# A change to a kernel

A Trainium2 kernel in Tile. Each change is traced through the code before it is run; then its result is given, and at the end why.

## The inputs

From the reference program:

~~~python
D_MODEL = 1024
BATCH = 1
SEQ = 1024
DEPTH = 2
N_MIXERS = 2
N_META = 16
POOL_WINDOWS = (2, 4, 8, 16)
N_POOL_GROUPS = len(POOL_WINDOWS)
POOL_GC = D_MODEL // N_POOL_GROUPS
HEAD_DIM = 64
N_HEADS = D_MODEL // (2 * HEAD_DIM)
V_DIM = 2 * HEAD_DIM
Q_BLOCK = 128
N_BUCKETS = 32
MAX_DISTANCE = 128
D_FF = ((8 * D_MODEL + 3 * 256 - 1) // (3 * 256)) * 256
N_POOL_LAYERS = (DEPTH + 1) // 2
N_ATTN_LAYERS = DEPTH // 2
RMS_EPS = 1e-6
NEG_INF = -1e30
kernel_name = "hybrid_pool_diffattn_swiglu"
_drawn_inputs = setup_inputs
def setup_inputs(seed: int = 0) -> dict:
    key = jax.random.key(seed)
    ks = jax.random.split(key, 20)
    f32 = jnp.float32
    nrm = lambda k, s, sc: jax.random.normal(k, s, f32) * sc
    D, F = D_MODEL, D_FF
    return {
        "x": nrm(ks[0], (BATCH, SEQ, D), 1.0),
        "meta_tokens": nrm(ks[1], (N_META, D), 1.0),
        "rel_bias": nrm(ks[2], (N_BUCKETS, N_HEADS), 0.5),
        "mix_norm_g": 1.0 + nrm(ks[3], (DEPTH, D), 0.05),
        "ffn_norm_g": 1.0 + nrm(ks[4], (DEPTH, D), 0.05),
        "pool_w": nrm(ks[5], (N_POOL_LAYERS, N_POOL_GROUPS, POOL_GC, POOL_GC), POOL_GC ** -0.5),
        "pool_scale": 1.0 + nrm(ks[6], (N_POOL_LAYERS, D), 0.1),
        "attn_w_qkv": nrm(ks[7], (N_ATTN_LAYERS, D, 3 * D), D ** -0.5),
        "attn_w_o": nrm(ks[8], (N_ATTN_LAYERS, D, D), D ** -0.5),
        "lambda_q1": nrm(ks[9], (N_ATTN_LAYERS, HEAD_DIM), 0.1),
        "lambda_k1": nrm(ks[10], (N_ATTN_LAYERS, HEAD_DIM), 0.1),
        "lambda_q2": nrm(ks[11], (N_ATTN_LAYERS, HEAD_DIM), 0.1),
        "lambda_k2": nrm(ks[12], (N_ATTN_LAYERS, HEAD_DIM), 0.1),
        "subln_g": 1.0 + nrm(ks[13], (N_ATTN_LAYERS, V_DIM), 0.05),
        "ffn_w_gate": nrm(ks[14], (DEPTH, D, F), D ** -0.5),
        "ffn_w_up": nrm(ks[15], (DEPTH, D, F), D ** -0.5),
        "ffn_w_down": nrm(ks[16], (DEPTH, F, D), F ** -0.5),
        "final_norm_g": 1.0 + nrm(ks[17], (D,), 0.05),
    }
def setup_inputs(seed=0):
    import zlib
    import numpy as np
    out = dict(_drawn_inputs(seed))
    spreads = {}
    factors = {}
    for name, (base, spread) in spreads.items():
        noise = np.random.default_rng([zlib.crc32(name.encode()), seed]).standard_normal(out[name].shape)
        drawn = base * np.exp(spread * noise) if base else spread * noise
        out[name] = __import__('jax').numpy.asarray(drawn.astype(out[name].dtype))
    for name, factor in factors.items():
        out[name] = (out[name] * factor).astype(out[name].dtype)
    return out
~~~

## The kernel

This version passes the check below. Parts that the changes do not touch are left out, as marked.

~~~python
import math
from contextlib import ExitStack, nullcontext
import numpy as np
import concourse.bass as bass
import concourse.tile as tile
from concourse import mybir
F32 = mybir.dt.float32
F32R = mybir.dt.float32r
AF = mybir.ActivationFunctionType
ALU = mybir.AluOpType
AX = mybir.AxisListType
P = 128
D = 1024
KT = D // P
N_META = 16
SEQ = 1024
L = SEQ + N_META
# ... lines 18 to 20 left out
HD = 64
WC = (348, 348, 344)
C0 = (0, 348, 696)
NCH = 3
WMAX = 348
# ... lines 26 to 32 left out
FINLAG = (0, 14, 7)
LASTPOOL = 3
PAIRS = {1: 0, 3: 2, 5: 4, 7: 6}
OUTS = ({0: 0, 2: 1, 4: 3, 6: 5, 7: 7}, PAIRS, PAIRS)
JOB = 6
NPRE = 3
EARLY = 4
HALF = 512
OFF1 = {1: 0, 2: 512, 0: 768}
W1 = {1: 512, 2: 256, 0: 256}
NT = 6
NRING = 5
PLAN = [1, 0, 1, 2, 1, 0, 2, 13]
PLANB = [4, 3, 2, 6, 0, 3, 2, 1]
PLAN6 = [1, 5, 1, 2, 1, 13, 1, 1]
PLAN6B = [3, 2, 0, 4, 0, 0, 3, 3]
PLAN7 = [3, 4, 1, 1, 0, 2, 10, 0]
PLAN7B = [8, 1, 4, 7, 0, 9, 1, 3]
KB = 116
NKB = 9
NBUCK = 32
MAXDIST = 128
EPS = 1e-6
NEG = -1e30
LAMBDA_INIT = 0.8 - 0.6 * math.exp(-0.3 * 1)
BW = 240
NU = BW + P - 1
VCOLS = {"mix0": 0, "ffn0": 8, "mix1": 16, "ffn1": 24, "fin": 32, "pscale": 40, "subg": 48}
PACE = {1: (1, 0.75, 1, 1, 0.7), 2: (4, 1, 1, 1.5, 0.7)}
ORD = {getattr(mybir.EngineType, n) for n in ("PE","Activation","DVE","Pool",)}
def kblocks(n):
    return [(b, min(KB, L - b * KB)) for b in range(-(-n // KB))]
def drain(*gens):
    gens = list(gens)
    while gens:
        for g in list(gens):
            if next(g, gens) is gens:
                gens.remove(g)
def fill(gen, n):
    for _ in range(n):
        next(gen, None)
def weave(main, side):
    debt = 0.0
    for lead in side:
        debt += lead or 0.0
        while debt >= 1.0:
            next(main, None)
            debt -= 1.0
def seq(*gens):
    for g in gens:
        yield from g
class Trunk:
    def __init__(self, ctx, tc, ap):
        self.ctx, self.tc, self.nc, self.ap = ctx, tc, tc.nc, ap
        nc = self.nc
        self.const = ctx.enter_context(tc.tile_pool(name="const", bufs=1))
        self.xnp = ctx.enter_context(tc.tile_pool(name="xnp", bufs=6))
# ... lines 90 to 96 stand in the diff
        c = self.const
        self.ident = c.tile([P, P], F32, name="ident")
        self.ones = c.tile([P, P], F32, name="ones")
        self.vec = c.tile([P, 49], F32, name="vec")
        self.eps = c.tile([P, 1], F32, name="eps")
        self.flip = c.tile([P, P], F32, name="flip")
        nc.vector.memset(self.ones, 1.0)
        nc.vector.memset(self.eps, EPS)
        self.hs = None
        self.pre = {0: {"w": {}}}
    def gcol(self, nm, k):
        o = VCOLS[nm] + k
        return self.vec[:, o : o + 1]
    def psb(self, nm):
        return self.psB.tile([P, 512], F32, tag="b", name=nm)
    def psa(self, nm):
        return self.psA.tile([P, 2, 512], F32, tag="a", name=nm)
    def slot(self, i, dt, nm):
        return self.keep.tile([P, 3 * WMAX], dt, tag=f"d{i}", name=nm)
    def small(self, dt, nm):
        return self.keep.tile([P, WMAX], dt, tag="ah", bufs=7, name=nm)
    def fetch_w(self, src, pool, nm, tag, raw=None):
        if raw is None:
            raw = self.wp.tile([P, D], F32, tag="raw", bufs=2, name=f"raw_{nm}")
        self.nc.sync.dma_start(raw, src)
        return raw, pool, nm, tag
    def split_w(self, raw, pool, nm, tag, eng=None, pieces=1):
        nc = self.nc
        eng = eng or nc.vector
        if pool is self.keep:
            wh, wl = (self.slot(2 * self.nd + i, F32R, f"{nm}_{s}")[:, :D] for i, s in enumerate("hl"))
            self.nd = (self.nd + 1) % 4
        else:
            wh = pool.tile([P, D], F32R, tag=f"{tag}h", name=f"{nm}_h")
            wl = pool.tile([P, D], F32R, tag=f"{tag}l", name=f"{nm}_l")
        nc.scalar.copy(wh, raw)
        step = D // pieces
        for o in range(0, D, step):
            sl = slice(o, o + step)
            eng.tensor_tensor(wl[:, sl], raw[:, sl], wh[:, sl].bitcast(F32), op=ALU.subtract)
        return wh, wl
    def load_w(self, src, pool, nm, tag, eng=None, pieces=1):
        return self.split_w(*self.fetch_w(src, pool, nm, tag), eng, pieces)
    def mm3(self, out, w, x, first, last, skip=False):
        nc = self.nc
        wh, wl = w
        xh, xl = x
        nc.tensor.matmul(out, wh, xh, start=first, stop=False, skip_group_check=skip)
        nc.tensor.matmul(out, wh, xl, start=False, stop=False, skip_group_check=skip)
        nc.tensor.matmul(out, wl, xh, start=False, stop=last, skip_group_check=skip)
# ... lines 147 to 153 stand in the diff
        late = []
        for k in range(KT):
            if ys:
                next(ys)
# ... lines 158 to 167 stand in the diff
                terms.append(sq)
            elif k:
                eng = nc.vector if (ys and k > LASTPOOL) or (w > WMAX and k % 2) else nc.gpsimd
                def add(eng=eng, acc=acc, x=(acc if n else prev), sq=sq):
                    eng.tensor_tensor(acc[:, :w], x[:, :w], sq[:, :w], op=ALU.add)
                if ys and eng is nc.vector:
                    late.append(add)
                else:
                    add()
                n = 1
            else:
                n = 0
            prev = sq
        for _ in range(lag):
            yield
        if ys:
# ... lines 184 to 190 stand in the diff
    def rstd_tail(self, out, terms, w, nm, wide=False, ps=None):
        nc = self.nc
        acc = terms[0]
        if wide:
            pair = self.psa(f"msr_{nm}")
# ... lines 196 to 209 stand in the diff
                src = st[:n, 2, c0:c1]
                nc.vector.tensor_reduce(src, ps[:n, : nt * ncol].rearrange("p (i j) -> p j i", j=ncol)[:, c0:c1, :], op=ALU.add, axis=AX.X)
            nc.scalar.activation(st[:n, 0, c0:c1], src, AF.Sqrt, bias=self.eps[:n], scale=1.0 / D)
            nc.vector.reciprocal(st[:n, 1, c0:c1], st[:n, 0, c0:c1])
        yield
# ... lines 215 to 220 stand in the diff
        out = {}
        drain(self.rstd_gen(out, h, a, b, nm, lag))
        return out[nm]
    def norm_gen(self, out, h, c, a, b, g, nm, lag=9, npool=3, acc=None, wide=False, ps=None):
        nc = self.nc
        w = b - a
        o = {}
        yield from self.rstd_gen(o, h, a, b, nm, lag, wide) if acc is None else self.rstd_tail(o, acc, w, nm, wide, ps)
        r = o[nm]
        yield
        xh = self.xnp.tile([P, KT, XW], F32R, tag="xx", name=f"xh_{nm}")
        xl = self.xnp.tile([P, KT, XW], F32R, tag="xx", name=f"xl_{nm}")
        for k in range(KT):
            t = self.tp.tile([P, WMAX], F32, tag="xt", bufs=3, name=f"xt_{nm}_{k}")
            nc.vector.scalar_tensor_tensor(t[:, :w], h[:, k, a:b], self.gcol(g, k), r[:, :w], op0=ALU.mult, op1=ALU.mult)
            nc.scalar.copy(xh[:, k, a:b], t[:, :w])
            eng = nc.gpsimd if (k % 2 == 1 and k // 2 < npool) else nc.vector
            eng.tensor_tensor(xl[:, k, a:b], t[:, :w], xh[:, k, a:b].bitcast(F32), op=ALU.subtract)
            yield
        out[c] = (xh, xl)
    def norm_split(self, h, c, a, b, g, nm, lag=9, npool=3):
        out = {}
        drain(self.norm_gen(out, h, c, a, b, g, nm, lag, npool))
        return out[c]
    def new_h(self, nm, cs=range(NCH)):
        pools = (self.keep, self.keep, self.hp2)
        return [pools[c].tile([P, KT, WMAX], F32, tag=f"h{c}", name=f"h{c}_{nm}") for c in cs]
    def open_ffn_pools(self, ctx):
        tc = self.tc
        self.fp = ctx.enter_context(tc.tile_pool(name="fp", bufs=7, reuse_waits="tile"))
        self.tp = ctx.enter_context(tc.tile_pool(name="tp", bufs=2, reuse_waits="tile"))
        self.hp2 = ctx.enter_context(tc.tile_pool(name="hp2", bufs=1, reuse_waits="tile"))
    def band_setup(self, mx, raw):
        nc = self.nc
        zero = self.tp.tile([P, WMAX], F32, tag="xt", bufs=3, name="zero")[:, :ZPAD]
        self.bt = mx.tile([P, ZPAD + 4 * (BANDW + ZPAD)], F32R, name="bt")
        self.bdl = mx.tile([P, 4, HALO], F32R, name="bdl")
        nc.vector.memset(zero, 0.0)
        nc.vector.tensor_copy(self.bt[:, :ZPAD], zero)
        body = self.bt[:, ZPAD:].rearrange("p (g n) -> p g n", g=4)
        for g in range(4):
            nc.vector.tensor_copy(body[:, g, BANDW:], zero)
        for j in range(2):
            g = slice(2 * j, 2 * j + 2)
            nc.vector.tensor_copy(body[:, g, :BANDW], raw[j][:, : 2 * BANDW].rearrange("p (g n) -> p g n", g=2))
        self.bt0 = []
        for g in range(4):
            d = raw[g // 2][:, 2 * BANDW + (g % 2) * HALO : 2 * BANDW + (g % 2) * HALO + HALO]
            nm = f"bt0_{g}"
            t = self.fp.tile([P, WMAX], F32R, tag="al", name=nm) if g % 2 else self.small(F32R, nm)
            nc.gpsimd.tensor_copy(t[:, HALO:256], body[:, g, HALO:256].bitcast(F32))
            nc.gpsimd.tensor_copy(t[:, :HALO], d)
            nc.gpsimd.tensor_tensor(self.bdl[:, g, :], d, t[:, :HALO].bitcast(F32), op=ALU.subtract)
            self.bt0.append(t)
    def tok_tile(self, c):
        n = WC[c] + (HALO if c else 0)
        return self.xnp.tile([P, 3, D], F32, tag="xx", name=f"tr_{c}"), [min(P, n - P * j) for j in range(3)]
    def tok_load(self, c, tok, order=(0, 1, 2)):
        nc, ap = self.nc, self.ap
        lead = HALO if c else 0
        xl, rows = tok
        for j in order:
            r = rows[j]
            t0 = C0[c] - lead + P * j
            nc.sync.dma_start(xl[:r, j, :], ap["xtok"][t0 : t0 + r])
        return xl, rows
    def tok_tools(self, c, raw, rows):
# ... lines 288 to 290 left out
        st = [self.tp.tile([P, 3], F32, tag="tst", bufs=6, name=f"tst_{c}_{j}") for j in range(3)]
        def stat(j):
            r = rows[j]
# ... lines 294 to 296 left out
        def hi(j, eng):
            r = rows[j]
# ... lines 299 to 302 left out
            else:
                eng.tensor_scalar(xh[:r, j, :], src, rs, None, op0=ALU.mult)
        def lo(j):
            r = rows[j]
            nc.vector.scalar_tensor_tensor(xl[:r, j, :], raw[:r, j, :], st[j][:r, 2:3], xh[:r, j, :].bitcast(F32), op0=ALU.mult, op1=ALU.subtract)
        return xh, xl, stat, hi, lo
    def pool_mm(self, c, ps, k, t, j, start, stop):
        xh, xl, rows = t
# ... lines 311 to 314 left out
        r = rows[j]
# ... lines 316 to 321 left out
        xh, xl, _ = t
        g, fs = k // 2, slice(k * P, k * P + P)
        self.nc.tensor.matmul(ps[:, :HALO], xh[:, 0, fs], self.bdl[:, g, :], start=False, stop=False)
    def pool_split(self, c, ps, ks, pp):
        nc = self.nc
        w = WC[c]
        for k in ks:
            ph = self.small(F32R, f"ph_{c}_{k}")
            nc.scalar.activation(ph[:, :w], ps[k][:, :w], AF.Copy, scale=self.gcol("mix0", k))
            pl = self.fp.tile([P, WMAX], F32R, tag="al", name=f"pl_{c}_{k}")
            pp[k] = ph[:, :w], pl[:, :w]
        for k in ks:
            ph, pl = pp[k]
            nc.vector.scalar_tensor_tensor(pl, ps[k][:, :w], self.gcol("mix0", k), ph.bitcast(F32), op0=ALU.mult, op1=ALU.subtract)
    def pool_out(self, c, m, pp, pw):
# ... lines 337 to 343 left out
        self.nc.vector.scalar_tensor_tensor(h[:, m, :w], ps[:, :w], self.gcol("pscale", m), h[:, m, :w], op0=ALU.mult, op1=ALU.add)
    def start(self, mx, tok, raw_band, pw, pre, nxt, load_rest):
# ... lines 346 to 348 left out
        rows = tok[1]
        xh, xl, stat, hi, lo = self.tok_tools(0, *tok)
        t = (xh, xl, rows)
# ... lines 352 to 354 left out
        for _ in range(NWARM):
# ... lines 356 to 381 left out
        acc = self.tp.tile([P, WMAX], F32, tag="acc", bufs=3, name="acc_f00")
        terms = [acc]
# ... lines 384 to 389 left out
        def square(g):
            for m in (2 * g, 2 * g + 1):
                sq = sqs[m] = self.tp.tile([P, WMAX], F32, tag="sq", bufs=4, name=f"sq_f00_{m}")
                nc.scalar.activation(sq[:, :w], h[:, m, :w], AF.Square)
                if m > NPRE:
                    if m % 2:
                        nc.vector.tensor_tensor(sq[:, :w], sqs[m - 1][:, :w], sq[:, :w], op=ALU.add)
                        terms.append(sq)
                elif m:
                    nc.gpsimd.tensor_tensor(acc[:, :w], (acc if m > 1 else sqs[0])[:, :w], sq[:, :w], op=ALU.add)
# ... lines 400 to 406 left out
        def norm():
            ng.append(self.norm_gen(out, h, 0, 0, w, "ffn0", "f00", acc=terms, ps=ms[0]))
            next(ng[0])
# ... lines 410 to 415 left out
        steps = {
# ... lines 417 to 425 left out
            "n": norm, "r": lambda: next(ng[0]), "x": load_rest,
        }
        for nm in START.split():
            steps[nm]()
        ng = ng[0]
        drain(ng)
# ... lines 432 to 435 left out
    def mix_gen(self, c, tok, pw, terms, lead, rate, given):
        nc = self.nc
        acc = terms[0]
# ... lines 439 to 452 left out
        def square(g):
            for m in (2 * g, 2 * g + 1):
                sq = self.tp.tile([P, WMAX], F32, tag="sq", bufs=4, name=f"sq_f0{c}_{m}")
                nc.scalar.activation(sq[:, :w], h[:, m, :w], AF.Square)
                if m > 5:
                    terms.append(sq)
                elif m:
                    nc.gpsimd.tensor_tensor(acc[:, :w], (acc if m > 1 else pp["sq"])[:, :w], sq[:, :w], op=ALU.add)
                pp["sq"] = sq
# ... lines 462 to 473 left out
    def ffn(self, l, xn, rng, done, head=None, hook=None, tailhook=None, nf=2, pre=None, begin=None, cs=range(NCH)):
# ... lines 475 to 477 left out
        def phase_a(f, c, g, u, by_k=False):
# ... lines 479 to 488 left out
            st = self.tp.tile([P, WMAX], F32, tag="silu", bufs=3, name=f"s_{l}_{f}_{c}")
            nc.scalar.activation(st[:, :w], ps[:, 0, :w], AF.Silu)
            at = st
            nc.vector.tensor_tensor(at[:, :w], ps[:, 1, :w], st[:, :w], op=ALU.mult)
            ah = self.small(F32R, f"ah_{l}_{f}_{c}")
            al = self.fp.tile([P, WMAX], F32R, tag="al", name=f"al_{l}_{f}_{c}")
# ... lines 495 to 515 left out
        for j, fs in enumerate(chunks):
# ... lines 517 to 522 left out
            if first:
# ... lines 524 to 528 left out
                if True:
                    for n, c in enumerate(cs):
                        main = seq(*[phase_a(f, c, *ws[f], True) for f in fs], phase_b(j, fs, c))
                        if head and n + 1 < NCH:
                            weave(main, head(n + 1))
                        drain(main)
                if hook:
                    hook()
            elif j == 1:
                self.nd = 0
                tw = self.twist0(xn)
                run = seq(*[phase_a(f, c, *ws[f]) for c in (1, 0, 2) for f in fs])
                while not next(tw):
                    fill(run, 3)
                while not next(tw):
                    fill(run, 2)
                drain(run)
            elif last:
                drain(self.down0(j - 1, acts), tw)
                for f in fs:
                    load_d(f)
                aa = [seq(*[phase_a(f, c, *ws[f]) for f in fs]) for c in cs]
                drain(seq(aa[0], aa[1], phase_b(j, fs, cs[0])))
                drain(phase_b(j, fs, cs[1], range(HOLD)), done(cs[0]))
                drain(aa[2])
                drain(phase_b(j, fs, cs[1], range(HOLD, KT)))
                tailhook()
                drain(phase_b(j, fs, cs[2]), done(cs[1]))
                drain(done(cs[2]))
            else:
                sg = {}
                drain(self.gate0(j, xn, sg))
                drain(self.down0(j - 1, acts))
                drain(self.up0(j, xn, sg, acts))
# ... lines 563 to 568 left out
    def unit0(self, src, nm):
        t = self.ring0(nm)
        hi, lo = t[:, :HALF], t[:, HALF:]
# ... lines 572 to 577 left out
    def t0(self, nm):
        tags = ("silu", "sq", "acc", "xt", "sq", "silu", "acc", "xt", "sq", "silu", "acc", "xt", "sq")
        self.nt0 = getattr(self, "nt0", -1) + 1
        tag = tags[self.nt0 % len(tags)]
        return self.tp.tile([P, WMAX], F32, tag=tag, bufs=4 if tag == "sq" else 3, name=nm)
    def twist0(self, xn):
        V = self.nc.vector
        rows = [self.slot(i, F32R, f"tw_{i}") for i in range(8)]
        def row(i):
            return rows[i // 3][:, i % 3 * WMAX : i % 3 * WMAX + WMAX]
        T = self.T0 = {(n, hl, k): row((n - 1) * 8 + hl * 4 + k) for n in (1, 2, 3) for hl in range(2) for k in range(4)}
        for k in range(4):
            for hl in range(2):
                T[4, hl, k] = xn[1][hl][:, k, :WMAX]
        def part(j, i, k):
            return [xn[j][hl][:, 4 * i + k, :WMAX].bitcast(F32) for hl in range(2)]
        def pair(n, k):
            return [T[n, hl, k] for hl in range(2)]
        def diff(nm, a, b, op=ALU.subtract):
# ... lines 597 to 627 left out
    def wino0(self, p, nm, src, xn, use):
        nc, ap = self.nc, self.ap
        V, G = nc.vector, nc.gpsimd
        held = {}
# ... lines 632 to 639 left out
        A = {(i + 1, k + 1): raw[i][:, k * HALF : k * HALF + HALF] for i in range(2) for k in range(2)}
        w2 = WC[2]
        xw = self.psa(f"xw_{nm}0_{p}")
        X, W = (xw[:, i, :WMAX] for i in range(2))
# ... lines 644 to 663 left out
        Y = bank("y0")[:, :WMAX]
# ... lines 665 to 681 left out
        Z = bank("z0")[:, :WMAX]
# ... lines 683 to 689 left out
    def gate0(self, p, xn, s):
# ... lines 691 to 697 left out
        yield from self.wino0(p, "g", "gate", xn, use)
    def up0(self, p, xn, s, acts):
        nc = self.nc
        def use(i, j, t):
            d = s.pop((i, j)) if j == 2 else t
            nc.vector.tensor_tensor(d, t, d if j == 2 else s.pop((i, j)), op=ALU.mult)
            ah = self.small(F32R, f"ah0_{p}_{i}_{j}")[:, : WC[j]]
            al = self.fp.tile([P, WMAX], F32R, tag="al", name=f"al0_{p}_{i}_{j}")[:, : WC[j]]
            self.split(d, ah, al)
            acts[2 * p + i, j] = (ah, al)
        yield from self.wino0(p, "u", "up", xn, use)
    def down0(self, p, acts):
# ... lines 710 to 712 left out
        for q in range(2):
            u = [self.unit0(raw[i][:, q * HALF : q * HALF + HALF], f"d0_{p}_{q}{i}") for i in range(2)]
# ... lines 715 to 724 left out
    def setup_bias(self):
# ... lines 726 to 730 left out
        with tc.tile_pool(name="su", bufs=1) as su:
# ... lines 732 to 744 left out
            pr = su.tile([P, 2, HD], F32, name="pr")
            nc.vector.tensor_tensor(pr[:, 0, :], lv[:, 0, :], lv[:, 1, :], op=ALU.mult)
            nc.vector.tensor_tensor(pr[:, 1, :], lv[:, 2, :], lv[:, 3, :], op=ALU.mult)
            sm = su.tile([P, 2], F32, name="sm")
            nc.vector.tensor_reduce(sm, pr, op=ALU.add, axis=AX.X)
# ... lines 750 to 752 left out
            nc.vector.tensor_scalar(self.subg, self.gcol("subg", 0), 1.0 - LAMBDA_INIT, None, op0=ALU.mult)
# ... lines 754 to 762 left out
    def attn_prep(self, h):
# ... lines 764 to 774 left out
        v = self.keep.tile([P, KT, WMAX], F32R, tag=f"h{c}", name=f"vhl_{h}").rearrange("p k n -> p (k n)")
        s["vhl"] = v[:KB, : NKB * 2 * P].rearrange("p (b n) -> p b n", n=2 * P)
# ... lines 777 to 780 left out
    def proj_step(self, h, s, xn, step):
# ... lines 782 to 797 left out
        if wi == 0:
            o -= N_META
            sc = HD ** -0.5
            for m in range(2):
# ... lines 802 to 804 left out
                nc.vector.scalar_tensor_tensor(q[oth, o : o + w], ps[own, :w], sc, q[own, o : o + w].bitcast(F32), op0=ALU.mult, op1=ALU.subtract)
# ... lines 806 to 820 left out
    def v_split(self, h, s, c):
# ... lines 822 to 824 left out
        for i, (kb, rows) in enumerate(kblocks(L)[3 * c : 3 * c + 3]):
            nc.tensor.transpose(pt[:rows, i, :], vt[:, i * KB : i * KB + rows], self.ident)
        full = 3 if c < 2 else 2
        parts = [(0, full, KB)] + ([(2, 3, L - 8 * KB)] if c == 2 else [])
        for i0, i1, rows in parts:
            vh = s["vhl"][:rows, 3 * c + i0 : 3 * c + i1, 0:P]
            vl = s["vhl"][:rows, 3 * c + i0 : 3 * c + i1, P : 2 * P]
            nc.scalar.copy(vh, pt[:rows, i0:i1, :])
            nc.vector.tensor_tensor(vl, pt[:rows, i0:i1, :], vh.bitcast(F32), op=ALU.subtract)
# ... lines 834 to 843 left out
    def scores(self, h, s, i):
# ... lines 845 to 863 left out
        def score(out, m, ka, kb, low):
            if low:
                nc.tensor.matmul(out, qz[m], s["kl"][:, ka:kb], start=False, stop=True)
            else:
                nc.tensor.matmul(out, s["qs", m][:, qsl], s["kd", m][:, ka:kb], start=True, stop=False)
# ... lines 869 to 881 left out
        if nseg == 1:
            tail = t[:, :, w - bw : w]
            nc.vector.tensor_tensor(tail, tail, bias.unsqueeze(1).to_broadcast([P, 2, bw]), op=ALU.add)
            nc.vector.tensor_reduce(negm, t[:, :, :w], op=ALU.max, axis=AX.X, negate=True)
        for m in (1, 0):
            nm = negm[:, m : m + 1]
            if nseg == 2:
                tail = main[m][:, nseg - 1, w - bw : w]
                nc.vector.tensor_tensor(tail, tail, bias, op=ALU.add)
# ... lines 891 to 905 left out
            if m:
                nc.vector.tensor_tensor(rs[:, 1:2], rs[:, 1:2], self.lam, op=ALU.mult)
                nc.gpsimd.tensor_scalar(e[:, :n], e[:, :n], rs[:, 1:2], 1.0, op0=ALU.mult, op1=ALU.mult)
            E[m] = e
        nc.vector.scalar_tensor_tensor(E[0][:, :n], E[0][:, :n], rs[:, 0:1], E[1][:, :n], op0=ALU.mult, op1=ALU.subtract)
        nb = -(-n // KB)
        end = min(nb * KB, L)
# ... lines 913 to 915 left out
    def flip_a(self, h, i, a):
# ... lines 917 to 919 left out
        ah = self.ap_pool.tile([KB, NKB, P], F32R, tag="ath", bufs=1, name=f"ath_{h}_{i}")
        al = self.ap_pool.tile([KB, NKB, P], F32R, tag="atl", bufs=1, name=f"atl_{h}_{i}")
        for b0 in range(0, len(bl), 4):
            grp = bl[b0 : b0 + 4]
            pt = self.psb(f"at_{h}_{i}_{b0}").rearrange("p (b n) -> p b n", n=P)
            for j, (kb, rows) in enumerate(grp):
                nc.tensor.transpose(pt[:rows, j, :], a[:, kb * KB : kb * KB + rows], self.ident)
            rows = grp[0][1]
            assert all(r == rows for _, r in grp)
            hv = ah[:rows, b0 : b0 + len(grp), :]
            nc.scalar.copy(hv, pt[:rows, : len(grp), :])
            nc.vector.tensor_tensor(al[:rows, b0 : b0 + len(grp), :], pt[:rows, : len(grp), :], hv.bitcast(F32), op=ALU.subtract)
        return ah, al
    def attend(self, h, s, i, aa, o8, ssq):
# ... lines 934 to 938 left out
        def full(j):
            kb, rows = bl[j]
            nc.tensor.matmul(po[:, : 2 * P], ah[:rows, kb, :], s["vhl"][:rows, kb, :], start=j == 0, stop=j == nl)
        for j in range(nl):
            full(j)
        for kb, rows in bl:
            nc.tensor.matmul(po[:, :P], al[:rows, kb, :], s["vhl"][:rows, kb, :P], start=False, stop=False)
# ... lines 946 to 950 left out
    def finish_head(self, h, o8, ssq):
# ... lines 952 to 956 left out
        nc.gpsimd.tensor_tensor(o8, o8, r8.unsqueeze(2).to_broadcast([P, 8, P]), op=ALU.mult)
        return o8
    def store_head(self, h, o8, ox, rng):
        nc = self.nc
        for j in range(2):
# ... lines 962 to 970 left out
            for p0, p1, hv, lv in pieces:
                src = pt[:, p0 - lo : p1 - lo]
                nc.scalar.activation(hv, src, AF.Copy, scale=self.subg)
                nc.vector.scalar_tensor_tensor(lv, src, self.subg, hv.bitcast(F32), op0=ALU.mult, op1=ALU.subtract)
# ... lines 975 to 982 left out
    def part8(self, t, hl, k):
        o = k * HALF if k < 6 else (2 * hl + k - 6) * HALF
        return (t[0][hl] if k < 6 else t[1][0])[:, o : o + HALF]
    def load_ox(self, j, t, h0, h1):
        lo = HALF * j
        for hl in range(2):
            for a, b in ((h0, min(h1, 6)), (max(h0, 6), h1)):
                if a < b:
                    src = self.odram[a:b, hl, :, lo : lo + HALF].rearrange("h p n -> p h n")
                    o = a * HALF if a < 6 else (2 * hl + a - 6) * HALF
                    dst = t[0][hl] if a < 6 else t[1][0]
                    self.nc.sync.dma_start(dst[:, o : o + (b - a) * HALF].rearrange("p (h n) -> p h n", n=HALF).bitcast(F32), src)
    def wo_early_gen(self, oxs, ws):
        nc = self.nc
        q = HALF // 2
# ... lines 998 to 1015 left out
    def attention(self, xn, rng):
        tc = self.tc
        self.odram = tc.dram_tile((NH, 2, P, SEQ), F32, name="odram")
        with tc.tile_pool(name="att", bufs=1, reuse_waits="tile") as apool, tc.tile_pool(name="att_s", bufs=4, reuse_waits="tile") as sp:
# ... lines 1020 to 1035 left out
            for h in range(NH):
                nxt = None
                if h + 1 < NH:
# ... lines 1039 to 1042 left out
                    plan = PLAN
                    after = PLANB
                    if h == NH - 2:
# ... lines 1046 to 1048 left out
                        plan, after = PLAN6, PLAN6B
                    filler = self.proj_gen(h + 1, nxt, xn, order)
                    if h == NH - 2:
                        filler = seq(filler, self.wo_early_gen(ox, ws))
                else:
                    plan, after = PLAN7, PLAN7B
                o8 = apool.tile([P, 8, P], F32, tag="o8", bufs=2, name=f"o8_{h}")
                ssq = sp.tile([P, 8], F32, tag="ssq", bufs=2, name=f"ssq_{h}")
                for i in range(8):
                    n = plan[i]
# ... lines 1059 to 1134 left out
    def tt(self, nm, dt=F32):
        return self.tmp.tile([P, HALF], dt, tag="t", name=nm)
    def norm_half(self, j, g, nm, out):
# ... lines 1138 to 1140 left out
        for k in range(KT):
            sq = self.tt(f"sq_{nm}_{k}")
            nc.scalar.activation(sq, h[:, k, :], AF.Square)
            if k % 4 == 0:
                accs.append(sq)
            else:
                eng = nc.vector if k > 3 else nc.gpsimd
                eng.tensor_tensor(accs[-1], accs[-1], sq, op=ALU.add)
# ... lines 1149 to 1157 left out
        pr = self.psb(f"mr_{nm}")
        for i in range(4):
            nc.tensor.matmul(pr[:, i * P : i * P + P], st[:, 1, i : i + 1].to_broadcast([P, P]), self.ident, start=True, stop=True)
        r = self.tt(f"r_{nm}")
        nc.scalar.copy(r, pr)
# ... lines 1163 to 1166 left out
        for k in range(KT):
            t = self.tt(f"xt_{nm}_{k}")
            nc.vector.scalar_tensor_tensor(t, h[:, k, :], self.gcol(g, k), r, op0=ALU.mult, op1=ALU.mult)
# ... lines 1170 to 1177 left out
    def unit(self, src, nm, pool=None, tag="u", eng=None, f2=False):
        t = (pool or self.ring).tile([P, 2, HALF], F32R, tag=tag, name=nm)
# ... lines 1180 to 1190 left out
    def twist_gen(self, x):
# ... lines 1192 to 1195 left out
        def diff(nm, a, b, op=ALU.subtract, eng=V):
# ... lines 1197 to 1206 left out
        tq = {(n, hl): self.tq.tile([P, 4, HALF], F32R, tag=f"T{n}{hl}", name=f"T{n}{hl}") for n, hl in ((3, 1), (2, 0), (2, 1), (1, 0), (1, 1))}
        self.T = {}
        for k in range(4):
# ... lines 1210 to 1212 left out
            o = (4 + k % 2) * HALF
            self.T[3, 0, k] = x[k // 2][1][0][:, o : o + HALF]
# ... lines 1215 to 1236 left out
    def acts1(self, ps, f, lo, w, s, ah, al):
# ... lines 1238 to 1240 left out
        nc.vector.tensor_tensor(st[:, :w], ps[:, 1, :w], st[:, :w], op=ALU.mult)
        self.split(st[:, :w], ah[:, s, lo : lo + w], al[:, s, lo : lo + w])
    def plain_up(self, f, x, lo, w, gu, s, a):
        j, o = divmod(lo, HALF)
# ... lines 1245 to 1252 left out
    def gu_units(self, f, nm, late=None):
        ap = self.ap
        raw = self.raw2([ap["gate"][FT + f], ap["up"][FT + f]], f"raw_{nm}")
        return [[self.unit(raw[:, g, i * HALF : i * HALF + HALF], f"{nm}_{g}{i}", *((late, f"e{g}{i}") if late and g + i else ())) for i in range(2)] for g in range(2)]
    def wino(self, p, nm, src, x, use):
        nc, ap = self.nc, self.ap
        V, G = nc.vector, nc.gpsimd
        held = {}
        def hold(i, j, b):
            if nm == "u" and i == j == 1:
                t = self.actp.tile([P, HALF], F32, tag="ex", name=f"c{nm}_{p}_{i}{j}")
# ... lines 1264 to 1272 left out
        A = {(i + 1, k + 1): raw[:, i, k * HALF : k * HALF + HALF] for i in range(2) for k in range(2)}
# ... lines 1274 to 1312 left out
        put(0, 1, X)
        put(1, 1, X)
        yield
    def new_a(self, p):
        return [self.actp.tile([P, 2, 2 * HALF], F32R, tag=f"a{i}", name=f"a{i}_{p}") for i in "hl"]
    def gate_gen(self, p, x, s):
        def use(i, j, t):
            s[i, j] = t
            self.nc.scalar.activation(t, t, AF.Silu)
        yield from self.wino(p, "g", "gate", x, use)
    def up_gen(self, p, x, s, a):
        def use(i, j, t):
            self.nc.vector.tensor_tensor(t, t, s.pop((i, j)), op=ALU.mult)
            self.split(t, *(v[:, i, j * HALF : j * HALF + HALF] for v in a))
        yield from self.wino(p, "u", "up", x, use)
    def down_raw(self, p):
        return self.raw2([self.ap["down"][FT + 2 * p + i] for i in range(2)], f"raw_d_{p}")
    def down_unit(self, p, raw, q, pool=None, tag="u"):
        return self.unit(raw[:, :, 2 * q * P : 2 * q * P + 2 * P], f"d_{p}_{q}", pool, tag, f2=True)
    def down_mm(self, ps, u, e, a, lo, w, fs, first, last):
        for i in fs:
            ww = [t[:, i * 2 * P + e * P : i * 2 * P + e * P + P] for t in u]
            self.mm3(ps, ww, [t[:, i, lo : lo + w] for t in a], first and i == fs[0], last and i == fs[-1])
    def down_add(self, m, lo, w, ps):
        h = self.H[:, m, lo : lo + w]
        self.nc.vector.tensor_tensor(h, h, ps, op=ALU.add)
    def down_gen(self, p, a):
        raw = self.down_raw(p)
        for q in range(4):
            u = self.down_unit(p, raw, q)
            for e in range(2):
                m = 2 * q + e
                for lo in (0, HALF):
                    ps = self.psb(f"yd_{p}_{m}_{lo}")
                    self.down_mm(ps, u, e, a, lo, HALF, (0, 1), True, True)
                    self.down_add(m, lo, HALF, ps)
                yield
    def down_chunk(self, p, us, a, lo, w):
        for m in range(KT):
            ps = self.psb(f"yd_{p}_{m}_{lo}")[:, :w]
            self.down_mm(ps, us[m // 2], m % 2, a, lo, w, (0, 1), True, True)
            self.down_add(m, lo, w, ps)
            yield
    def down_last(self, p, us, a, lo, w):
        ps = [self.psa(f"yd_{p}_0_{lo}")[:, 0, :w]] + [self.psb(f"yd_{p}_{m}_{lo}")[:, :w] for m in range(1, 5)]
        for m in range(5):
            self.down_mm(ps[m], us[m // 2], m % 2, a, lo, w, (0,), True, False)
        yield a[0][:, 1, lo:]
        for m in range(KT):
            if m > 4:
                ps.append(self.psb(f"yd_{p}_{m}_{lo}")[:, :w])
                self.down_mm(ps[m], us[m // 2], m % 2, a, lo, w, (0,), True, False)
            self.down_mm(ps[m], us[m // 2], m % 2, a, lo, w, (1,), False, True)
            self.down_add(m, lo, w, ps[m])
            yield
    def final_rstd(self, c, ro, ys=None, extra=None):
        nc = self.nc
        w, o = W1[c], OFF1[c]
        h = self.H[:, :, o : o + w]
        for _ in self.rstd_gen(ro, h, 0, w, f"fin{c}", FINLAG[c], c == 1, ys, extra):
            if ys:
                for k in (1, 4, 6):
                    nc.scalar.activation(h[:, k, :], h[:, k, :], AF.Copy, scale=self.gcol("fin", k))
            yield
    def final_out(self, c, ro, pk=()):
        nc, ap = self.nc, self.ap
# ... lines 1379 to 1390 stand in the diff
            yield
    def layer1(self, ox, ws, part):
        nc, tc, ap = self.nc, self.tc, self.ap
        NP = FT // 2
        with ExitStack() as right, ExitStack() as left:
            with tc.using_default_side("right"):
                hp = right.enter_context(tc.tile_pool(name="hp", bufs=1, reuse_waits="tile"))
                self.tmp = right.enter_context(tc.tile_pool(name="tmp", bufs=NT, reuse_waits="tile"))
            self.H = H = hp.tile([P, KT, 2 * HALF], F32, name="H")
            self.hh = [H[:, :, j * HALF : j * HALF + HALF] for j in range(2)]
            for j in range(2):
                nc.sync.dma_start(self.hh[j], self.hdram[:, :, N_META + j * HALF : N_META + j * HALF + HALF])
            x = {}
            wr = []
            for i in range(2):
                t = self.keep.tile([P, KT, WMAX], F32R, tag=f"h{i}", name=f"wor_{i}").rearrange("p k n -> p (k n)")
                raw = self.wp.tile([P, D], F32, tag="raw", bufs=2, name=f"raw_wor_{i}")
                nc.sync.dma_start(raw, ap["wo2"][i])
                self.split(raw, t[:, :D], t[:, D : 2 * D])
                wr.append((t[:, :D], t[:, D : 2 * D]))
            for m in range(4):
                ws[m] = self.load_w(ap["wo"][m], self.keep, f"wo_{m}", "d")
            drain(self.wo_last(ox[0], wr))
            n0 = self.norm_half(0, "ffn1", "f10", x)
            drain(self.wo_gen(list(range(4, KT)) + list(range(4)), ox[1], ws, part), n0)
            self.wk.close()
            self.rawp = left.enter_context(tc.tile_pool(name="rawp", bufs=2, reuse_waits="tile"))
            self.ring = left.enter_context(tc.tile_pool(name="ring", bufs=NRING, reuse_waits="tile"))
            self.actp = left.enter_context(tc.tile_pool(name="actp", bufs=1, reuse_waits="tile"))
            self.z = [self.actp.tile([P, HALF], F32, tag=f"z{i}", name=f"z{i}") for i in range(4)]
            a = self.new_a(0)
            n1 = self.norm_half(1, "ffn1", "f11", x)
            gu = {}
            def plain(j, f):
                if f not in gu:
                    gu[f] = self.gu_units(f, f"c{f}{j}")
                yield from self.plain_up(f, x, j * HALF, HALF, gu[f], f % 2, a)
            def paced(gen, side, step):
                for n, _ in enumerate(gen):
                    if n % step == step - 1 and side:
                        if next(side[0], True):
                            side.clear()
            drain(seq(plain(0, 0), plain(0, 1)), n1)
            del gu[0]
            tqx = ExitStack()
            self.tq = tqx.enter_context(tc.tile_pool(name="tq", bufs=1, reuse_waits="tile"))
            tw = self.twist_gen(x)
            paced(seq(plain(1, 1), plain(1, 0)), [tw], 4)
            paced(self.down_gen(0, a), [tw], 2)
            a = self.new_a(1)
            one = [tw]
            paced(seq(plain(1, 2), plain(1, 3)), one, 4)
            while one and not next(tw):
                pass
            del gu[2]
            paced(seq(plain(0, 3), plain(0, 2)), [tw], 3)
            for p in range(2, NP - 1):
                s = {}
                drain(self.gate_gen(p, x, s))
                drain(self.down_gen(p - 1, a))
                a = self.new_a(p)
                drain(self.up_gen(p, x, s, a))
            p = NP - 1
            drain(tw)
# ... lines 1455 to 1461 stand in the diff
            down = self.down_gen(p - 1, prev)
            drain(aa(0, 1))
            drain(down)
            drain(aa(0, 2))
            drain(aa(0, 0))
            gu[1] = self.gu_units(2 * p + 1, "e1", late)
            raw = self.down_raw(p)
            us = [self.down_unit(p, raw, q, late, f"d{q}") for q in range(4)]
            drain(aa(1, 1))
            drain(self.down_chunk(p, us, a, OFF1[1], W1[1]))
            ro = {}
            drain(seq(aa(1, 2), self.down_chunk(p, us, a, OFF1[2], W1[2])), self.final_rstd(1, ro))
# ... lines 1474 to 1484 stand in the diff
    def run(self):
        nc, tc, ap = self.nc, self.tc, self.ap
        full = [(0, w) for w in WC]
        tail = [(N_META, WC[0]), (0, WC[1]), (0, WC[2])]
        self.hdram = hdram = tc.dram_tile((P, KT, L), F32, name="hdram")
        with ExitStack() as fctx:
            self.open_ffn_pools(fctx)
            self.hs = self.new_h("0", (0,))
            def load_x(c):
                src = ap["x"][:, KT * C0[c] : KT * (C0[c] + WC[c])].rearrange("p (k n) -> p k n", k=KT)
                for k0 in (0, 4):
                    nc.sync.dma_start(self.hs[c][:, k0 : k0 + 4, : WC[c]], src[:, k0 : k0 + 4, :])
            warm = self.warm = self.const.tile([P, 1], F32, name="warm")
            nc.scalar.activation(warm, self.eps, AF.Sqrt)
            mctx = ExitStack()
            mx = mctx.enter_context(tc.tile_pool(name="mx", bufs=1, reuse_waits="tile"))
            nc.sync.dma_start(self.vec, ap["vecs"])
            tok = {0: self.tok_tile(0)}
            self.tok_load(0, tok[0], (1,))
            raw_band = []
            for j in range(2):
                t = self.tp.tile([P, WMAX], F32, tag="silu", bufs=3, name=f"raw_band{j}")
                n = 2 * (BANDW + HALO)
                nc.sync.dma_start(t[:, :n], ap["band"][:, j * n : j * n + n])
                raw_band.append(t)
            self.tok_load(0, tok[0], (0, 2))
            pw = [self.fetch_w(ap["pw"][j], self.keep, f"pw{j}", "d") for j in range(2)]
            pre = {"gu": {}, "d": {}}
            def fetch_gu(f, sides=(0, 1)):
                if f not in pre["gu"]:
                    pre["gu"][f] = [], self.new_h("w", (2 - f,))[0].rearrange("p k n -> p (k n)")
                jobs, stage = pre["gu"][f]
                for i in sides:
                    n = ("gate", "up")[i]
                    jobs.append(self.fetch_w(ap[n][f], self.wp, f"{n}0_{f}", "w", stage[:, i * D : i * D + D]))
            def load_rest():
                self.hs += self.new_h("0", (1, 2))
                load_x(1)
                load_x(2)
            load_x(0)
            nc.sync.dma_start(self.ident, ap["ident"])
            tok[1] = self.tok_tile(1)
            self.tok_load(1, tok[1], (1,))
            fetch_gu(0, (0,))
            self.tok_load(1, tok[1], (0,))
            fetch_gu(0, (1,))
            self.tok_load(1, tok[1], (2,))
            fetch_gu(1)
            for f in range(2):
                pre["d"][f] = self.fetch_w(ap["down"][f], self.keep, f"down0_{f}", "d")
            nc.sync.dma_start(self.flip, ap["flip"])
            xn0, xn1 = {}, {}
            pws = []
            given = {2: {}}
            def begin():
                pws[:], xn0[0], tok[1], given[1] = self.start(mx, tok[0], raw_band, pw, pre, tok[1], load_rest)
                tok[2] = self.tok_load(2, self.tok_tile(2))
            def head(c):
                w = WC[c]
                acc = self.tp.tile([P, WMAX], F32, tag="acc", bufs=3, name=f"acc_f0{c}")
                terms = [acc]
# ... lines 1546 to 1558 left out
                for n, _ in enumerate(self.norm_gen(xn0, self.hs[c], c, 0, w, "ffn0", f"f0{c}", acc=terms)):
# ... lines 1560 to 1563 left out
            def done(c):
                yield from self.norm_gen(xn1, self.hs[c], c, 0, WC[c], "mix1", f"m1{c}", wide=c > 0)
# ... lines 1566 to 1570 left out
        ox, ws, part = self.attention(xn1, tail)
# ... lines 1572 to 1607 left out
def kernel(**inputs):
    import concourse.bacc as _bacc
    from concourse.bass_utils import run_bass_kernel_spmd as _run
# ... lines 1611 to 1649 left out
~~~

## The check

Each version is built for the chip and then run in the instruction-level simulator with its race detector on. The run must end, and the outputs must be finite and agree with the reference within bounds. A version can fail by a data race, a semaphore race, a deadlock, NaN or inf, wrong values, a read of memory that it has not written, or a refusal by the build. The simulator fills memory that was never written with NaN and refuses most reads of bytes that still belong to an earlier tile. Tile gives a tile its slot at its first write; tiles of one tag take their slots in the order in which the code first writes them, while other ready work may be reordered; a deadlock over slots is found when the kernel is built. The race detector takes semaphore waits and drains, with what follows from them, as order. Queue order serves between TensorE's matmuls and transposes, except in the row-tile case below; on another engine it does not order a compute instruction's write after an earlier compute instruction's read, whatever the distance. It also counts as data races, when nothing orders them, two engines on one PSUM bank and 32-partition quadrant, reads included; two matmuls from different row tiles of one tiling mode into one bank and quadrant; and two Pool instructions in which different Q7 cores both read or both write the same 16 partitions, the cores being counted from each operand's start partition. A wait on an engine's compute instruction covers its earlier compute instructions. Most reads of SBUF or PSUM bytes last written under another tensor's name are refused, padding included.

## Change 1, to the kernel above

~~~diff
--- before.py
+++ after.py
@@ -90,7 +90,7 @@
         self.wk = ctx.enter_context(ExitStack())
         self.wp = self.wk.enter_context(tc.tile_pool(name="wp", bufs=4))
         self.keep = self.wk.enter_context(tc.tile_pool(name="keep", bufs=1))
-        self.tw = WMAX
+        self.tw, self.nacc, self.nsq = WMAX, 3, 4
         self.nd = 0
         self.psA = ctx.enter_context(tc.tile_pool(name="psA", bufs=2, space=bass.MemoryType.PSUM))
         self.psB = ctx.enter_context(tc.tile_pool(name="psB", bufs=4, space=bass.MemoryType.PSUM))
@@ -147,7 +147,7 @@
     def rstd_gen(self, out, h, a, b, nm, lag=9, wide=False, ys=None, extra=None):
         nc = self.nc
         w = b - a
-        acc = self.tp.tile([P, self.tw], F32, tag="acc", bufs=3, name=f"acc_{nm}")
+        acc = self.tp.tile([P, self.tw], F32, tag="acc", bufs=self.nacc, name=f"acc_{nm}")
         terms = [acc]
         if ys:
             nc.scalar.activation(self.warm, next(ys)[:, 0:1].bitcast(F32), AF.Sqrt, bias=self.eps, scale=0.0)
@@ -158,10 +158,10 @@
                 next(extra)
                 if late:
                     late.pop()()
-            sq = self.tp.tile([P, self.tw], F32, tag="sq", bufs=4, name=f"sq_{nm}_{k}")
+            sq = self.tp.tile([P, self.tw], F32, tag="sq", bufs=self.nsq, name=f"sq_{nm}_{k}")
             nc.scalar.activation(sq[:, :w], h[:, k, a:b], AF.Square)
             if ys and k == LASTPOOL + 1:
-                acc = self.tp.tile([P, self.tw], F32, tag="acc", bufs=3, name=f"acc2_{nm}")
+                acc = self.tp.tile([P, self.tw], F32, tag="acc", bufs=self.nacc, name=f"acc2_{nm}")
                 terms.append(acc)
                 n = 0
             elif ys and k == KT - 1:
@@ -184,7 +184,8 @@
             drain(extra)
         yield from self.rstd_tail(out, terms, w, nm, wide)
     def stat_mm(self, ps, t, w, i):
-        blk = [(j, min(KB, w - j)) for j in range(0, w, KB)]
+        kb = KB if w % P else P
+        blk = [(j, min(kb, w - j)) for j in range(0, w, kb)]
         for j, (o, n) in enumerate(blk):
             c = i * len(blk) + j
             self.nc.tensor.matmul(ps[:n, c : c + 1], t[:, o : o + n], self.ones[:, 0:1], start=True, stop=True)
@@ -196,14 +197,15 @@
         given = ps is not None
         if not given:
             ps = pair[:, 0, :] if wide else self.psb(f"ms_{nm}")
-        blk = [(j, min(KB, w - j)) for j in range(0, w, KB)]
+        kb = KB if w % P else P
+        blk = [(j, min(kb, w - j)) for j in range(0, w, kb)]
         ncol, nt = len(blk), len(terms)
         rows = min(n for _, n in blk)
         st = self.tp.tile([P, 3, 5], F32, tag="st", bufs=2, name=f"st_{nm}")
         for i, t in enumerate(terms):
             if not given:
                 self.stat_mm(ps, t, w, i)
-        parts = [(0, ncol, KB)] if rows == KB else [(0, ncol - 1, KB), (ncol - 1, ncol, rows)]
+        parts = [(0, ncol, kb)] if rows == kb else [(0, ncol - 1, kb), (ncol - 1, ncol, rows)]
         for c0, c1, n in parts:
             src = ps[:n, c0:c1]
             if nt > 1:
@@ -215,6 +217,8 @@
         pr = pair[:, 1, :] if wide else self.psb(f"mr_{nm}")
         for j, (o, n) in enumerate(blk):
             nc.tensor.matmul(pr[:, o : o + n], st[:n, 1, j : j + 1].to_broadcast([n, P]), self.ident[:n, :n], start=True, stop=True)
+        if nm == "fin0":
+            out[nm, "p"] = pr
         nc.scalar.copy(acc[:, :w], pr[:, :w])
         out[nm] = acc
     def rstd(self, h, a, b, nm, lag=0):
@@ -1379,12 +1383,13 @@
         w, o = W1[c], OFF1[c]
         h = self.H[:, :, o : o + w]
         r = ro[f"fin{c}"]
+        rv = ro.get((f"fin{c}", "p"), r)
         for k in range(KT):
             hk = h[:, k, :]
             if k in pk:
                 nc.gpsimd.tensor_tensor(hk, hk, r[:, :w], op=ALU.mult)
             else:
-                nc.vector.scalar_tensor_tensor(hk, hk, self.gcol("fin", k), r[:, :w], op0=ALU.mult, op1=ALU.mult)
+                nc.vector.scalar_tensor_tensor(hk, hk, self.gcol("fin", k), rv[:, :w], op0=ALU.mult, op1=ALU.mult)
             if k in OUTS[c]:
                 k0 = OUTS[c][k]
                 nc.sync.dma_start(ap["out"].rearrange("(k p) n -> p k n", p=P)[:, k0 : k + 1, o : o + w], h[:, k0 : k + 1, :])
@@ -1455,7 +1460,7 @@
             tqx.close()
             late = left.enter_context(tc.tile_pool(name="late", bufs=1, reuse_waits="tile"))
             self.tp = left.enter_context(tc.tile_pool(name="tpl", bufs=2, reuse_waits="tile"))
-            self.tw = HALF
+            self.tw, self.nacc, self.nsq = HALF, 4, 3
             prev, a = a, self.new_a(p)
             gu = [self.gu_units(2 * p, "e0"), None]
             aa = lambda s, c: self.plain_up(2 * p + s, x, OFF1[c], W1[c], gu[s], s, a)
@@ -1474,11 +1479,22 @@
             o1 = self.final_out(1, ro)
             tail = self.final_rstd(2, ro)
             for n, _ in enumerate(aa(1, 0)):
-                next(tail, None)
+                if n < 6:
+                    next(tail)
                 if n % 2:
                     next(o1)
-            drain(tail)
-            extra = seq(o1, self.final_out(2, ro))
+            o2 = self.final_out(2, ro)
+            def plan():
+                next(tail)
+                next(tail)
+                yield
+                next(o1)
+                yield
+                next(tail, None)
+                yield
+                yield from o1
+                yield from o2
+            extra = plan()
             with tc.manual_schedule(engines=ORD):
                 drain(self.final_rstd(0, ro, self.down_last(p, us, a, OFF1[0], W1[0]), extra))
                 drain(self.final_out(0, ro, (1, 4, 6)))
~~~

### Trace

1. The diff, hunk by hunk:
 - `__init__`: adds `self.nacc = 3` and `self.nsq = 4`.
 - `rstd_gen`: `bufs` of tags "acc" and "sq" come from those names, in three places.
 - `stat_mm` and `rstd_tail`: block size 128 instead of 116 where `w % P == 0`; this touches `ps`, `st` and `parts`.
 - `rstd_tail`: for "fin0" the psB tile `pr` is also kept in `out["fin0", "p"]`.
 - `final_out`: the VectorE multiply reads `rv`, a PSUM tile for c = 0.
 - `layer1`: `nacc, nsq = 4, 3` in pool "tpl".
 - End of `layer1`: only six steps of `tail` in the `aa(1, 0)` loop; the rest of `tail`, then `o1` and `o2`, move into `plan()`, used as `extra` under `tc.manual_schedule(engines=ORD)`.

2. Space and block size. In "tpl" the "acc" tag gains one [128, 512] fp32 slot and "sq" loses one, each 2 KiB per partition, so the sum is unchanged. Layer 0 widths 348 and 344 leave remainders 92 and 88 modulo 128, so KB = 116 stays. For 512 the blocks are 4 of 128 and for 256 they are 2 of 128. Then `rows == kb`, one part covers all columns, `st` has 5 columns, and `self.ident[:128, :128]` is whole. With fin0's three terms, `nt * ncol` is 6 columns. This closes.

3. Are three "sq" slots enough for fin0? Tiles sq0..sq2 take slots 0..2. sq3 needs sq0 released, and its only other reader is the Pool add at k = 1, already emitted. At k = 5 the VectorE add goes into `late`; it is popped at k = 6 before sq6 is made. sq7 reuses sq4's slot, and sq4's reader, that same add, is emitted by then. sq7 stays for `stat_mm`. No cycle arises here. fin2 has `ys` None and width 256 < 348, so every add is issued at once on Pool.

4. Are four "acc" slots enough? Order of first writes: acc fin1, acc fin2, acc fin0, acc2 fin0. Four tiles meet four slots, so acc2 at k = 4 needs no release even though `o1` still reads acc fin1 then. The larger count matches the later `o1`.

5. `rv` in PSUM. VectorE takes `hk` from SBUF, a pointer scalar from `vec`, and one tensor from PSUM; the Trainium skill's PSUM page allows at most one PSUM tensor input, so the operand is legal. The Pool branch still reads `r`, which is SBUF. `nc.scalar.copy(acc[:, :w], pr[:, :w])` and the VectorE reads share a bank, and that page says that ScalarE and VectorE reads together collide; Tile orders same-bank pairs of two engines in one tensor. The tuple key is set before `final_out(0, ...)` runs. This closes.

6. How many steps does `tail` have? With `ys` None, `rstd_gen` does the whole k loop and then `for _ in range(lag): yield` with FINLAG[2] = 7. `rstd_tail` yields once, after the reciprocals. `final_rstd` passes each yield through. So there are 8 yields, and the ninth `next` finishes by writing `out["fin2"]`. The loop takes at most 6 (`if n < 6`), `plan` takes two, then `next(tail, None)` is the ninth. The yields of `plain_up` stand in left-out lines; with at least six the counts meet exactly, and `o2` finds `ro["fin2"]`.

7. How often is `extra` stepped? After `next(ys)` in the k loop comes `next(extra)`, eight times. `plan` yields three times itself, then `o1`'s remainder and eight from `o2`, so it is not exhausted early.

8. Where does each step of `tail` land? Step 7 reaches the seventh lag yield and issues nothing. Step 8 enters `rstd_tail`: `wide` is `c == 1`, False for fin2, and `ps` is None, so `ps = ... self.psb("ms_fin2")`, then `stat_mm` on TensorE writes it. Both steps lie before `plan`'s first `yield`, hence in the `next(extra)` at k = 0. Question: is a psB slot free there?

9. psB has `bufs=4`. Before the k loop, `next(ys)` (the warm activation's input) runs `down_last` to its first yield: `ps = [self.psa(...)] + [self.psb(...) for m in range(1, 5)]`, and five `down_mm` of `(0,)` with `first=True, last=False`. These write yd_0 in psA and yd_1..yd_4 in psB. All four psB slots are now taken.

10. At k = 0, `next(ys)` runs m = 0 only: the second `down_mm` and `down_add` on `ps[0]`, the psA tile. No psB tile is finished. Next, `next(extra)` emits the `stat_mm` matmuls of ms_fin2, the fifth psB tile in the window. Its slot requires yd_1 released, and yd_1's last accessors are `down_mm(ps[1], ..., (1,), False, True)` and `down_add(1, ...)`. Both are emitted at k = 1, after the `stat_mm`.

11. Could the scheduler move m = 1's matmul ahead of `stat_mm`? ORD contains "PE", and this section sits inside `with tc.manual_schedule(engines=ORD)`, whose purpose is to keep the written order on PE, Activation, DVE and Pool. TensorE then has `stat_mm(ms_fin2)` before the second half of yd_1. The first waits for yd_1's release; the release waits for a matmul behind it on the same queue. Each of yd_2, yd_3 and yd_4 is in the same position, since their second halves come at k = 2, 3 and 4. The cycle is complete.

12. Did the earlier arrangement meet this? There `drain(tail)` ran before the section, and `extra` held only `o1` and `final_out(2, ...)`, which allocate no PSUM. yd_5 to yd_7 are made at m = 5 to 7, after yd_1 to yd_3 have had their `down_add`. So four slots sufficed, and the moved `tail` is the new claim. mr_fin2, made at k = 2, would come later still and is never reached.

13. Forecast. The riskiest places besides this one, the shared reads of `pr` and the tag counts, close in steps 3 to 5. The slot cycle over tag "b" follows from printed lines, with the count of `plain_up` yields (at least six) the one unseen quantity. It does not depend on timing once the PE order is fixed. The build should find a deadlock over psB slots.

Verdict before the run: it deadlocks (chance of passing: 9 in 100).

### Result

The version deadlocked.

~~~text
DeadlockException: Deadlock detected!
Tile ms_fin2_19814 (needed by I-19816, InstMatmult from kernel.py::191) is waiting for a slot of tag 'b' of pool 'psB' (bufs=4); all of that tag's slots are held by yd_10_1_768_19790, yd_10_2_768_19791, yd_10_3_768_19792, yd_10_4_768_19793.
If the tiles on a line above must be live at the same time, raise bufs= for their tag or give some of them another tag.
  line 1662, in kernel: with tile.TileContext(nc, schedule_with_timeline_sim=True) as tc, ExitStack() as ctx:
~~~

## Trying a fix

Step 10 found it: ms_fin2 (I-19816, `stat_mm`) waits on tag 'b' of psB, whose 4 slots yd_10_1_768 to yd_10_4_768 hold. A repair must supply PSUM outside psB; `wide` takes psA's second slot for ms_fin2 and mr_fin2 alike, leaving `plan` intact.

~~~diff
--- before.py
+++ after.py
@@ -1374,5 +1374,5 @@
         w, o = W1[c], OFF1[c]
         h = self.H[:, :, o : o + w]
-        for _ in self.rstd_gen(ro, h, 0, w, f"fin{c}", FINLAG[c], c == 1, ys, extra):
+        for _ in self.rstd_gen(ro, h, 0, w, f"fin{c}", FINLAG[c], c > 0, ys, extra):
             if ys:
                 for k in (1, 4, 6):
~~~

In the window psA then holds only yd_0 and msr_fin2, two tiles for two slots; the tiles of `plain_up`, likely in psA, have their readers emitted earlier. In psB, yd_5 to yd_7, ms_fin0 and mr_fin0 reuse slots whose `down_add` is already emitted. The PSUM total is unchanged. The remaining risk is a hidden fault in the late reads of mr_fin0 by ScalarE and VectorE, which Tile should order by bank. Chance of passing: 88 in 100.

The patched version passed the check.

The pass confirms that the build no longer deadlocks and that the outputs agree with the reference; it was not run on a chip. The patch cures the fault for the check: ms_fin2 and mr_fin2 leave tag "b", and `plan()` stays whole. PSUM outside psB is one repair and not the only one, so "must" was too strong: the kernel before the change passed with these tiles in psB, because `drain(tail)` stood before the section. The patch gives up psA's second slot until mr_fin2 is copied at k = 2. That earlier psA readers are emitted by then was partly a guess at left-out lines of `plain_up`.

## Why change 1 failed

A tile's first write needs a free slot of its tag, and under a fixed engine order the release must not depend on an instruction that stands behind that write in its own queue. The slot rule comes from the message; that the release sits behind the waiter on TensorE comes from the code. Before the change, `drain(tail)` ahead of the section protected these lines: both PSUM tiles of fin2 were written, read and released before `down_last` took its four.

On a chip. The build stops while the instructions are being ordered, so no program exists and nothing reaches a chip.

The trace in hindsight. The forecast was right. Steps 8 to 10 decided it and hold: the eighth step of `tail` falls at k = 0, where m = 1 to 4 hold all four "b" slots and only m = 0 is finished. The message also agrees with the open count in step 6, at least six yields of `plain_up`, whose lines are left out. Step 11 took the meaning of `manual_schedule` from its name and from ORD; the result fits this, though no printed line defines it. The patched version's pass shows no second fault behind the first.

To carry over. When a generator that allocates tiles is moved into a section with a fixed engine order, count its steps to the one that first writes a tile. Then check that a slot of that tag is released without waiting, directly or through another engine, for an instruction behind that write in its queue.
